# A change to a kernel

A Trainium2 kernel in raw Bass for eight cores. Each change is traced through the code before it is run; then its result is given, and at the end why.

## The inputs

From the reference program:

~~~python
D_MODEL = 1024
BATCH = 8
SEQ = 2048
DEPTH = 2
HEAD_DIM = 64
A_HEADS = 4
DILATED_PATTERNS = ((128, 1), (512, 4), (2048, 16))
WIN_BLOCK = 64
B_HEADS = 8
MLA_Q_LORA = 384
MLA_KV_LORA = 256
MLA_NOPE = 64
MLA_ROPE = 32
MLA_V = 64
ROPE_THETA = 10000.0
C_HEADS = 4
DIFF_QK = 32
DIFF_V = 64
D_FF = 2816
QUERY_BLOCK = 128
EPS = 1e-6
NEG_INF = -1e30
A_COLS = 3 * A_HEADS * HEAD_DIM
B_COLS = MLA_Q_LORA + MLA_KV_LORA + MLA_ROPE
C_COLS = 2 * (C_HEADS * 2 * DIFF_QK) + C_HEADS * DIFF_V
N_IN = A_COLS + B_COLS + C_COLS
D_MIX = A_HEADS * HEAD_DIM + B_HEADS * MLA_V + C_HEADS * DIFF_V
def setup_inputs(seed: int = 0) -> dict:
    key = jax.random.key(seed)
    ks = iter(jax.random.split(key, 32))
    f32 = jnp.float32
    def dense(shape, fan_in):
        return jax.random.normal(next(ks), shape, f32) * (fan_in ** -0.5)
    def gain(shape):
        return 1.0 + 0.02 * jax.random.normal(next(ks), shape, f32)
    return {
        "x": jax.random.normal(next(ks), (BATCH, SEQ, D_MODEL), f32),
        "positions": jnp.broadcast_to(jnp.arange(SEQ, dtype=jnp.int32), (BATCH, SEQ)),
        "ffn1_norm": gain((DEPTH, D_MODEL)),
        "ffn1_w_gate": dense((DEPTH, D_MODEL, D_FF), D_MODEL),
        "ffn1_w_up": dense((DEPTH, D_MODEL, D_FF), D_MODEL),
        "ffn1_w_down": dense((DEPTH, D_FF, D_MODEL), D_FF),
        "mix_norm": gain((DEPTH, D_MODEL)),
        "w_in": dense((DEPTH, D_MODEL, N_IN), D_MODEL),
        "mla_q_norm": gain((DEPTH, MLA_Q_LORA)),
        "mla_w_uq": dense((DEPTH, MLA_Q_LORA, B_HEADS * (MLA_NOPE + MLA_ROPE)), MLA_Q_LORA),
        "mla_kv_norm": gain((DEPTH, MLA_KV_LORA)),
        "mla_w_ukv": dense((DEPTH, MLA_KV_LORA, B_HEADS * (MLA_NOPE + MLA_V)), MLA_KV_LORA),
        "diff_lambda_q1": 0.1 * jax.random.normal(next(ks), (DEPTH, DIFF_QK), f32),
        "diff_lambda_k1": 0.1 * jax.random.normal(next(ks), (DEPTH, DIFF_QK), f32),
        "diff_lambda_q2": 0.1 * jax.random.normal(next(ks), (DEPTH, DIFF_QK), f32),
        "diff_lambda_k2": 0.1 * jax.random.normal(next(ks), (DEPTH, DIFF_QK), f32),
        "diff_head_norm": gain((DEPTH, DIFF_V)),
        "w_out": dense((DEPTH, D_MIX, D_MODEL), D_MIX),
        "ffn2_norm": gain((DEPTH, D_MODEL)),
        "ffn2_w_gate": dense((DEPTH, D_MODEL, D_FF), D_MODEL),
        "ffn2_w_up": dense((DEPTH, D_MODEL, D_FF), D_MODEL),
        "ffn2_w_down": dense((DEPTH, D_FF, D_MODEL), D_FF),
        "final_norm": gain((D_MODEL,)),
    }
~~~

## The kernel

This version passes the check below. Parts that the changes do not touch are left out, as marked.

~~~python
import math
import collections
import contextlib
import numpy as np
import ml_dtypes
import concourse.bass as bass
import concourse.mybir as mybir
from concourse.bass_utils import run_bass_kernel_spmd
F32 = mybir.dt.float32
BF16 = mybir.dt.bfloat16
F16 = mybir.dt.float16
I32 = mybir.dt.int32
# ... lines 13 to 22 left out
LAG = 3
CB = 1440
def _host_consts():
# ... lines 26 to 32 left out
    cmask = c.astype(ml_dtypes.bfloat16)
# ... lines 34 to 68 left out
class Tally:
    def __init__(self):
        self.count, self.mark, self.dry, self.sem = {}, {}, True, {}
        self.slot, self.freed = collections.defaultdict(int), set()
    def up(self, name, key, by=1):
        c = self.count[name] = self.count.get(name, 0) + by
        if self.dry:
            assert (name, key) not in self.mark, (name, key)
            self.mark[(name, key)] = c
        assert self.mark[(name, key)] == c, (name, key)
        return self.sem.get(name), by
    def free(self, s, key):
        assert self.dry or self.slot[key] == s
        self.freed.add(key)
        return self.sem.get("free%d" % s), 1
    def dma(self, name, key):
        return self.up(name, key, 16)
    def at(self, name, key):
        return 1 if self.dry else self.mark[(name, key)]
# ... lines 88 to 94 left out
        self.e, self.T, self.seen = e, T, {}
    def wait_ge(self, name, value):
        if value > self.seen.get(name, 0):
            if not self.T.dry:
                self.e.wait_ge(self.T.sem[name], value)
            self.seen[name] = value
class Slots:
    def __init__(self, T):
        self.T, self.i, self.prev, self.n = T, 0, {}, [0] * 4
    def take(self, key, s=None):
# ... lines 105 to 107 left out
        before = self.prev.get(s)
        self.prev[s] = key
        self.T.slot[key] = s
# ... lines 111 to 115 left out
def layout(arena_ap, ps, dr, out):
    t = L()
    t.dr, t.out, t.ps = dr, out, ps
    t.SL = [ps[:, i * 1024:(i + 1) * 1024] for i in range(4)]
    A = Arena(arena_ap, ARENA_WORDS)
    t.xT = A.alloc(8 * S * 4, F32).rearrange("p (c t) -> p c t", c=8)
    t.cst = A.alloc(384 * 4, F32)
    t.ones = A.alloc(128 * 2, BF16)
    t.ident = A.alloc(128 * 4, F32)
    t.col = {}
# ... lines 126 to 132 left out
        t.col[name] = n
# ... lines 134 to 143 left out
    t.diagA = z(140, 512 * 2, F16)
# ... lines 145 to 158 left out
    t.mixed = z(32, 8 * S * 2, BF16).rearrange("p (c t) -> p c t", c=8)
    t.cmask = z(56, 4096 * 2, BF16)
    t.wst = [z(128 + 6 * i, 8 * 384 * 2, BF16) for i in range(2)]
    t.PT = [z(120 + 2 * i, 1024 * 2, BF16) for i in range(4)]
# ... lines 163 to 166 left out
    t.k = [z(100 + 4 * i, S * 2, BF16) for i in range(2)]
    t.sqb = [z(92 + 2 * i, 1024 * 2, BF16) for i in range(3)]
    t.accB = z(108, 1024 * 4, F32)
    t.bcB = z(112, 1024 * 4, F32)
    t.wukv = z(116, 2 * 1024 * 2, BF16).rearrange("p (c f) -> p c f", c=2)
    t.wqc = t.wst[1].rearrange("p (c h e) -> p c h e", c=3, h=8)
    t.qA = [z(64 + 4 * i, S * 2, BF16) for i in range(2)]
    t.kA = [z(72 + 4 * i, S * 2, BF16) for i in range(2)]
    t.vA = z(80, 16 * 384 * 2, BF16).rearrange("p (k r e) -> p k r e", k=16, r=2)
    t.qC = [z(92 + 4 * i, S * 2, BF16) for i in range(2)]
# ... lines 177 to 182 stand in the diff
    t.sqC = z(136, 512 * 2, BF16)
    t.rsn = z(137, 512 * 4, F32)
    t.diagC = z(139, 512 * 2, F16)
    t.wout = z(64, 8 * D * 2, BF16).rearrange("p (c f) -> p c f", c=8)
    t.gfin = z(0, D * 4, F32)
    t.yb = [z(4 + 4 * i, D * 4, F32) for i in range(4)]
    t.junk = z(20, D * 4, F32)
    t.ssq = z(24, 16 * 4, F32)
    return t
_MASK = np.asarray(_host_consts()[1]).astype(np.float32)
def b_steps():
    return [(h, qh, kt) for h in range(8) for qh in range(2) for kt in range(16)]
def ac_steps():
    seq, g = [], 0
    for kind, n in (("a", 2), ("c", 4)):
        for qc in range(4):
            kts = list(range(16))
            if kind == "a":
                kts = [kt for kt in kts if _MASK[:, qc * 512 - 128 * kt + 1920:][:, 0:512].any()]
            for u in range(n):
                seq += [(kind, qc, u, kt, g, kt == kts[0], kt == kts[-1]) for kt in kts]
                g += 1
# ... lines 205 to 219 stand in the diff
for _l in range(DEPTH):
    STAGES += [("ffn", _l, 1), ("mix", _l, 0), ("ffn", _l, 2)]
def x_done(m, dc, th):
    l = m // 3
    if m % 3 == 1:
        return ("d", 2 * l, 1, dc, th)
    if m % 3 == 2:
        return ("wo", l, th, dc)
    return ("d", 2 * l - 1, 1, dc, th)
# ... lines 229 to 232 left out
def unit_order(first):
    return [(0, 0), (1, 0), (0, 1), (1, 1)] if first else [(0, 0), (0, 1), (1, 0), (1, 1)]
def sp_program(e, t, T):
    w = Waits(e, T)
    def loadx(tt):
        if tt >= 8:
            s = T.slot[("x", tt - 8)]
# ... lines 240 to 252 left out
    for l in range(DEPTH):
        for name, key, n in (("g1_", "ffn1_norm", 8), ("gm_", "mix_norm", 8), ("g2_", "ffn2_norm", 8),
                             ("gq_", "mla_q_norm", 3), ("gkv_", "mla_kv_norm", 2)):
            if (name, l) != ("g1_", 0):
                e.dma_start(out=cs(t, name + str(l), n), in_=t.dr[key][l].rearrange("(c p) -> p c", p=128),
                            allow_slow_non_contiguous=True).then_inc(*T.dma("cst", (name, l)))
        g64 = t.dr["diff_head_norm"][l].rearrange("(p o) -> p o", o=1)
        gd = t.col["gdh_%d" % l]
        for half in range(2):
            e.dma_start(out=t.cst[64 * half:64 * half + 64, gd:gd + 1], in_=g64,
                        allow_slow_non_contiguous=True).then_inc(*T.dma("cst", ("gdh", l, half)))
        for name, key in (("lq1_", "diff_lambda_q1"), ("lk1_", "diff_lambda_k1"),
                          ("lq2_", "diff_lambda_q2"), ("lk2_", "diff_lambda_k2")):
            e.dma_start(out=cs(t, name + str(l), 32), in_=t.dr[key][l].partition_broadcast(128),
                        allow_slow_non_contiguous=True).then_inc(*T.dma("cst", (name, l)))
    e.dma_start(out=t.diagA, in_=t.dr["c_diag"][:, 0:512]).then_inc(*T.dma("cst", "diagA"))
    e.dma_start(out=t.poski, in_=t.dr["positions"].rearrange("(t p) -> p t", p=128),
                allow_slow_non_contiguous=True).then_inc(*T.dma("cst", "all"))
    w.wait_ge("tab", T.at("tab", "sign"))
    e.dma_start(out=t.dr["i_tab"], in_=t.tab0[64:128, :]).then_inc(*T.dma("tabst", 0))
    for n in range(64):
        w.wait_ge("dist", T.at("dist", n))
        e.dma_start(out=t.dr["i_dist"][n], in_=t.dout[n % 2]).then_inc(*T.dma("dst%d" % (n % 2), n))
    def sums_out(kind, l, g, parts):
        key = ("acc", kind, l, g)
        s = T.slot[key]
        w.wait_ge("free%d" % s, T.at("free%d" % s, key))
        for i, (dst, src) in enumerate(parts):
            e.dma_start(out=dst, in_=src).then_inc(*T.dma("den", key if i == len(parts) - 1 else (key, i)))
        w.wait_ge("rcp", T.at("rcp", key))
        e.dma_start(out=t.dr["i_den"][g % 2].rearrange("(p i) -> p i", i=8), in_=t.den[g % 2]).then_inc(*T.dma("drt", key))
        w.wait_ge("drt", T.at("drt", key))
        if (kind, g) in (("b", 0), ("ac", 0)):
            return
        old = ("acc", kind, l, g - 1)
        w.wait_ge("fin", T.at("fin", old))
    for l in range(DEPTH):
        key = ("d", 2 * l, 1, 7, 1)
        w.wait_ge("full%d" % T.slot[key], T.at("full%d" % T.slot[key], key))
        w.wait_ge("tabst", T.at("tabst", 0))
        e.dma_start(out=t.tab[64:128, :], in_=t.dr["i_tab"]).then_inc(*T.dma("tabld", l))
        e.dma_start(out=t.cmask, in_=t.dr["c_mask"]).then_inc(*T.dma("cmask", l))
        for g in range(16):
            hh = g // 2 % 2
            dn = (1 - hh) * 64
            sums_out("b", l, g, [(t.den[g % 2], t.accB[dn:dn + 1, :])])
            e.dma_start(out=t.bcB[hh * 64:hh * 64 + 64, :], in_=t.dr["i_den"][g % 2].partition_broadcast(64)).then_inc(
                *T.dma("bc", ("acc", "b", l, g)))
        key = ("cv", l, 3)
        w.wait_ge("full%d" % T.slot[key], T.at("full%d" % T.slot[key], key))
        e.dma_start(out=t.diagC, in_=t.dr["c_diag"][:, 512:1024]).then_inc(*T.dma("diagC", l))
        for g in range(24):
# ... lines 305 to 307 left out
            if g < 8:
                sums_out("ac", l, g, [(d[0:64, :], a[64:65, 0:512]), (d[64:128, :], a[0:1, 512:1024])])
                for hh in range(2):
                    key = ("acc", "ac", l, g)
                    e.dma_start(out=t.bc[hh * 64:hh * 64 + 64, 0:512],
                                in_=row[hh * 512:(hh + 1) * 512].partition_broadcast(64)).then_inc(
                                    *T.dma("bc", key if hh else (key, 0)))
            else:
                hh = g % 2
                dn = (1 - hh) * 64
                sums_out("ac", l, g, [(d, a[dn:dn + 1, :])])
                e.dma_start(out=t.bc[hh * 64:hh * 64 + 64, :], in_=row.partition_broadcast(64)).then_inc(
                    *T.dma("bc", ("acc", "ac", l, g)))
    for th in range(2):
        key = ("u", 43, 1, th)
        w.wait_ge("full%d" % T.slot[key], T.at("full%d" % T.slot[key], key))
    e.dma_start(out=t.gfin, in_=t.dr["final_norm"].partition_broadcast(128)).then_inc(*T.dma("gfin", 0))
    for tt in range(16):
        s = T.slot[("y", tt)]
        w.wait_ge("free%d" % s, T.at("free%d" % s, ("y", tt)))
# ... lines 328 to 330 left out
def pool_program(e, t, T):
# ... lines 332 to 342 left out
    def load_dist(l, kind, end=4):
        for qc in range(1 if (kind, end) == ("c", 4) else 0, end):
            for j, last in dist_loads(kind, qc):
                if last is None:
                    w.wait_ge(*full(("cv", l, 3)))
                else:
                    key = ("sc", l, last)
                    w.wait_ge("free%d" % T.slot[key], T.at("free%d" % T.slot[key], key))
# ... lines 351 to 358 left out
    for kind, l, which in STAGES:
# ... lines 360 to 417 left out
def pe_program(e, t, T):
    w = Waits(e, T)
    R = Slots(T)
    st = {"np": 0, "nd": 0, "s": 0}
    def slot(key, s=None):
        s, before = R.take(key, s)
        if before is not None:
            w.wait_ge("free%d" % s, T.at("free%d" % s, before))
        return s
    def freed(key):
        s = T.slot[key]
        w.wait_ge("free%d" % s, T.at("free%d" % s, key))
# ... lines 430 to 445 left out
    def ffn(l, which):
# ... lines 447 to 449 left out
        for g, (f0, nfc) in enumerate(GROUPS):
            for p in range(nfc // 2):
# ... lines 452 to 455 left out
                first = g == 0 and p == 0
                for j, th in unit_order(first):
# ... lines 458 to 461 left out
                    for g_, nm in ((0, "g"), (1, "u")):
                        key = (nm, n_, j, th)
                        s = slot(key)
                        for c in range(8):
                            w.wait_ge("h", T.at("h", (m, th, c)))
                            for n in range(2):
                                tq = th * 2 + n
# ... lines 469 to 474 left out
            for dc in range(8):
                b = st["nd"] % 3
                w.wait_ge("wd%d" % b, T.at("wd%d" % b, st["nd"]))
# ... lines 478 to 497 left out
    def proj(key, m, wv, c0, th):
        s = slot(key)
        for c in range(8):
            w.wait_ge("h", T.at("h", (m, th, c)))
            for n in range(2):
                tq = th * 2 + n
# ... lines 504 to 528 left out
    def prep(l, h, u):
# ... lines 530 to 544 left out
        else:
            for kk in range(8):
                kt = (u - 8) * 8 + kk
# ... lines 548 to 551 left out
    def group_b(l):
        w.wait_ge("wb", T.at("wb", (l, "ukv")))
        w.wait_ge("wst1", T.at("wst1", (l, 3)))
        for key in (("cq", l, 1, 2), ("ckv", l, 1, 1)):
# ... lines 556 to 559 left out
        for i in range(256 + 2):
            if i < 256:
                h, qh, kt = B_SEQ[i]
# ... lines 563 to 573 left out
            if i >= 2:
                h, qh, kt = B_SEQ[i - 2]
# ... lines 576 to 583 left out
                ins.then_inc(*T.up("pv", ("b", l, i - 2)))
    def project_ac(l):
        m = 3 * l + 1
        R.i = 0
        for i, kind in ((4, "a"), (6, "c")):
            wv = piece(l, i, 384)
            for j, (nm, p) in enumerate((("q", 0), ("q", 1), ("k", 0))):
# ... lines 591 to 594 left out
                proj(("pj", l, kind + "k", 1, th), m, wv, 0, th)
            for k4 in range(4):
                key = (kind + "v", l, k4)
                s = slot(key)
                for kk in range(4):
                    kt = k4 * 4 + kk
                    for c in range(8):
                        ins = e.matmul(t.SL[s][:, kk * 256:(kk + 1) * 256], t.hT[:, c, kt * 128:(kt + 1) * 128],
                                       wv[:, c, 128:384], start=(c == 0), stop=(c == 7))
                ins.then_inc(*T.up("full%d" % s, key))
# ... lines 605 to 612 stand in the diff
                    for th in range(2):
                        freed(("pj", l, kind + nm, p, th))
            for k4 in range(4):
                freed((kind + "v", l, k4))
# ... lines 617 to 671 stand in the diff
        w.wait_ge("mixed", T.at("mixed", (l, 1, 1)))
        for k in range(16):
            th, dc = k // 8, k % 8
            if k == 5:
                s = slot(("nss", l, 3, 1), 3)
                head_sums(l, 3, 1, s)
            if k == 8:
                w.wait_ge("mixed", T.at("mixed", (l, 3, 1)))
            if k == 15:
                ss(m, 13)
            key = ("wo", l, th, dc)
            s = slot(key, k % 2)
            for c in range(8):
                for n in range(2):
                    ins = e.matmul(t.SL[s][:, n * 512:(n + 1) * 512], t.wout[:, c, dc * 128:(dc + 1) * 128],
                                   t.mixed[:, c, th * 1024 + n * 512:th * 1024 + (n + 1) * 512], start=(c == 0), stop=(c == 7))
# ... lines 688 to 693 left out
    transposes(0, 8)
    w.wait_ge("ones", T.at("ones", 0))
    for k in range(8):
        ss(0, k)
    for kind, l, which in STAGES:
        if kind == "ffn":
            ffn(l, which)
            continue
        R.i = 0
# ... lines 703 to 709 stand in the diff
        for c in range(8):
            freed(("d", 3, 1, c, tt // 8))
            ins = e.transpose(t.SL[s][:, c * 128:(c + 1) * 128], t.xT[:, c, tt * 128:(tt + 1) * 128], t.ident)
        ins.then_inc(*T.up("full%d" % s, ("y", tt)))
def act_program(e, t, T):
    w = Waits(e, T)
    st = {"np": 0, "k": 0}
    c_eps = cs(t, "rc", 1, 3)
    def full(key):
        s = T.slot[key]
        return s, "full%d" % s, T.at("full%d" % s, key)
    def freed(key):
        s = T.slot[key]
        w.wait_ge("free%d" % s, T.at("free%d" % s, key))
    def load(lo, hi):
        for tt in range(lo, hi):
            s, nm, v = full(("x", tt))
            w.wait_ge(nm, v)
            e.copy(t.xT[:, :, tt * 128:(tt + 1) * 128], t.SL[s].rearrange("p (c t) -> p c t", c=8)).then_inc(
                *T.free(s, ("x", tt)))
    def square(m, k):
# ... lines 731 to 736 left out
        if k >= 4:
            old = norm_items(m)[k - 4]
            w.wait_ge("ssd", T.at("ssd", (m,) + old))
        e.activation(t.sq[k % 4], t.xT[:, dc, th * 1024:(th + 1) * 1024], AF.Square).then_inc(*T.up("sq", (m, dc, th)))
    def scale(m, th):
        key = ("n", m, th)
# ... lines 743 to 745 left out
        e.activation(t.rs[:, tsl], t.SL[s], AF.Ln, bias=c_eps, scale=1.0 / D).then_inc(*T.free(s, key))
        freed(key)
        e.activation(t.rs[:, tsl], t.rs[:, tsl], AF.Exp, scale=-0.5).then_inc(*T.up("rs", (m, th)))
# ... lines 749 to 752 left out
    def ffn(l, which):
        f = 2 * l + which - 1
        m = 3 * l + (0 if which == 1 else 2)
        for g, (f0, nfc) in enumerate(GROUPS):
            for p in range(nfc // 2):
                n_ = st["np"]
                st["np"] += 1
                first = g == 0 and p == 0
                for j, th in unit_order(first):
                    if m == 0 and first and (j, th) == (0, 1):
# ... lines 763 to 767 left out
                        for l_ in range(DEPTH):
                            for nm in ("t1_", "t2_"):
                                e.activation(cs(t, nm + str(l_)), cs(t, nm + str(l_)), AF.Exp).then_inc(
# ... lines 771 to 779 left out
                    e.activation(t.sg[k % 2], t.SL[s], AF.Silu).then_inc(*T.free(s, key))
# ... lines 781 to 784 left out
    def latents(l):
        for nm, nchunk, nfeat in (("cq", 3, 384.0), ("ckv", 2, 256.0)):
            for th in range(2):
                for ci in range(nchunk):
                    s, sem, v = full((nm, l, th, ci))
                    w.wait_ge(sem, v)
                    old = (nm + "ss", l, 0) if th else (("cqss", l, 1) if nm == "ckv" else None)
                    if old:
                        w.wait_ge("full%d" % T.slot[old], T.at("full%d" % T.slot[old], old))
                    e.activation(t.sqb[ci], t.SL[s], AF.Square).then_inc(*T.up("lsq", (nm, l, th, ci)))
# ... lines 795 to 797 left out
                old = (nm, l, 0, nchunk - 1) if th else (("cq", l, 1, 2) if nm == "ckv" else None)
                if old:
                    freed(old)
                e.activation(t.bcB, t.SL[s], AF.Ln, bias=c_eps, scale=1.0 / nfeat).then_inc(*T.free(s, key))
                freed(key)
                e.activation(t.bcB, t.bcB, AF.Exp, scale=-0.5).then_inc(*T.up("lrs", (nm, l, th)))
    def group_b(l):
        for i in range(256):
            s, nm, v = full(("sb", l, i))
            w.wait_ge(nm, v)
            if i >= 4:
                w.wait_ge("pv", T.at("pv", ("b", l, i - 4)))
            e.activation(t.PT[i % 4], t.SL[s], AF.Exp).then_inc(*T.free(s, ("sb", l, i)))
    def project_ac(l):
        for kind, scl, q, k, v_ in (("a", 0.125, t.qA, t.kA, t.vA), ("c", 32.0 ** -0.5, t.qC, t.kC, t.vC)):
            for nm, p in (("q", 0), ("q", 1), ("k", 0), ("k", 1)):
                for th in range(2):
# ... lines 815 to 818 left out
                    e.activation(dst, t.SL[s], AF.Copy, scale=scl if nm == "q" else 1.0).then_inc(*T.free(s, key))
            w.wait_ge("vm", T.at("vm", (kind, l)))
            for k4 in range(4):
# ... lines 822 to 824 left out
                src = t.SL[s].rearrange("p (k r h e) -> p k r h e", k=4, r=2, h=2)
                for hv in range(2):
                    ins = e.copy(v_[:, k4 * 4:(k4 + 1) * 4, :, hv * 128:hv * 128 + 64], src[:, :, :, hv, :])
                ins.then_inc(*T.free(s, key))
    def head_scale(l, qc, p):
        key = ("nss", l, qc, p)
        s, sem, v = full(key)
        w.wait_ge(sem, v)
        e.activation(t.rsn, t.SL[s][:, 0:512], AF.Ln, bias=c_eps, scale=1.0 / 64.0).then_inc(*T.free(s, key))
# ... lines 834 to 840 stand in the diff
            if on_dve(i):
# ... lines 842 to 851 stand in the diff
            square(m, k)
            if k == 8:
                scale(m, 0)
            if k == 4:
                head_scale(l, 3, 1)
        square(m, 15)
        scale(m, 1)
    w.wait_ge("rc", T.at("rc", 0))
    load(0, 8)
# ... lines 861 to 865 left out
    for kind, l, which in STAGES:
        if kind == "ffn":
            ffn(l, which)
            continue
# ... lines 870 to 874 left out
    for tt in range(16):
# ... lines 876 to 880 left out
        e.activation(t.junk, t.SL[s], AF.Square, accum_out=sq_).then_inc(*T.up("ysq", tt))
        w.wait_ge("ysq", T.at("ysq", tt))
        e.activation(sq_, sq_, AF.Sqrt, bias=c_eps, scale=1.0 / D).then_inc(*T.up("yrt", tt))
def dve_program(e, t, T):
    w = Waits(e, T)
    st = {"np": 0, "k": 0}
# ... lines 887 to 890 left out
    def freed(key):
        s = T.slot[key]
        w.wait_ge("free%d" % s, T.at("free%d" % s, key))
    def tables():
# ... lines 895 to 899 left out
        for i in range(2):
            e.tensor_scalar(t.pqf[i], t.posi0[:, i * 1024:(i + 1) * 1024], 2.0 ** -10, None, ALU.mult).then_inc(
# ... lines 902 to 904 left out
        e.tensor_scalar(tab, tmp, rc[0], rc[2], ALU.mult, ALU.add).then_inc(*T.up("tab", 1))
        w.wait_ge("tab", T.at("tab", 1))
        e.tensor_scalar(pi_, tab, 1.0 / TWO_PI, None, ALU.mult).then_inc(*T.up("tab", 2))
# ... lines 908 to 910 left out
        e.scalar_tensor_tensor(tab, tmp, -TWO_PI, tab, ALU.mult, ALU.add).then_inc(*T.up("tab", 4))
        w.wait_ge("tab", T.at("tab", 4))
        e.tensor_scalar(tmp, tab, math.pi, -TWO_PI, ALU.is_gt, ALU.mult).then_inc(*T.up("tab", "gt"))
        w.wait_ge("tab", T.at("tab", "gt"))
        e.tensor_tensor(tab, tab, tmp, ALU.add).then_inc(*T.up("tab", 5))
        w.wait_ge("tab", T.at("tab", 5))
        e.tensor_scalar(tab, tab, -math.pi, math.pi, ALU.max, ALU.min).then_inc(*T.up("tab", 6))
    def distances(lo, hi):
        for n in range(lo, hi):
            qc, kt = n // 16, n % 16
            if n >= 2:
                w.wait_ge("dst%d" % (n % 2), T.at("dst%d" % (n % 2), n - 2))
            if n:
                w.wait_ge("dist", T.at("dist", n - 1))
# ... lines 925 to 927 left out
            e.scalar_tensor_tensor(t.dout[n % 2], t.ddif, -1.0, t.ddif, ALU.mult, ALU.max).then_inc(*T.up("dist", n))
    def table_signs():
        w.wait_ge("sin", T.at("sin", 0))
        e.tensor_scalar(t.tab0[64:128, :], t.tab0[64:128, :], t.cst[64:128, t.col["rc"] + 1:t.col["rc"] + 2], None,
                        ALU.mult).then_inc(*T.up("tab", "sign"))
    def lambdas():
        w.wait_ge("cst", T.at("cst", "all"))
        e.tensor_scalar(t.posk, t.poski, 2.0 ** -10, None, ALU.mult).then_inc(*T.up("posk", 0))
        last = None
        for l in range(DEPTH):
            for a, b, nm in (("lq1_", "lk1_", "t1_"), ("lq2_", "lk2_", "t2_")):
                if last:
                    w.wait_ge("lam", T.at("lam", last))
                e.tensor_tensor(t.lam, cs(t, a + str(l), 32), cs(t, b + str(l), 32), ALU.mult).then_inc(
# ... lines 942 to 944 left out
                last = (nm, l)
    def lambdas_end():
        for l in range(DEPTH):
# ... lines 948 to 951 left out
            e.tensor_scalar(cs(t, "gc_%d" % l), cs(t, "gdh_%d" % l), 1.0 - li, None, ALU.mult).then_inc(
                *T.up("lam", ("gc", l)))
    def norm(m, th):
# ... lines 955 to 957 left out
        for c in range(8):
            if m:
                freed(x_done(m, c, th))
            e.scalar_tensor_tensor(t.hT[:, c, tsl], t.xT[:, c, tsl], cs(t, gname, 1, c), t.rs[:, tsl],
                                   ALU.mult, ALU.mult).then_inc(*T.up("h", (m, th, c)))
    def ffn(l, which):
        f = 2 * l + which - 1
        m = 3 * l + (0 if which == 1 else 2)
        for g, (f0, nfc) in enumerate(GROUPS):
            for p in range(nfc // 2):
                n_ = st["np"]
                st["np"] += 1
                first = g == 0 and p == 0
# ... lines 971 to 974 left out
                for j, th in unit_order(first):
# ... lines 976 to 985 left out
                    e.tensor_tensor(t.aT[:, 2 * p + j, th * 1024:(th + 1) * 1024], t.sg[k % 2], t.SL[s],
                                    ALU.mult).then_inc(*T.free(s, key))
# ... lines 988 to 992 left out
            for dc in range(8):
                for th in range(2):
# ... lines 995 to 999 left out
                    e.scalar_tensor_tensor(xs, t.SL[s], 0.5, xs, ALU.mult, ALU.add).then_inc(*T.free(s, key))
# ... lines 1001 to 1003 left out
    def latents(l):
        for nm, nchunk, dst in (("cq", 3, t.cqn), ("ckv", 2, t.ckvn)):
            for th in range(2):
                w.wait_ge("lrs", T.at("lrs", (nm, l, th)))
                for ci in range(nchunk):
                    key = (nm, l, th, ci)
                    s = full(key)
                    e.scalar_tensor_tensor(dst[:, ci, th * 1024:(th + 1) * 1024], t.SL[s],
                                           cs(t, ("gq_%d" if nm == "cq" else "gkv_%d") % l, 1, ci), t.bcB,
                                           ALU.mult, ALU.mult).then_inc(*T.free(s, key))
        w.wait_ge("tabld", T.at("tabld", l))
        ra, rb = t.tab[0:32, 0:1024], t.tab[0:32, 1024:2048]
        for th in range(2):
# ... lines 1017 to 1020 left out
            e.tensor_tensor(rb, t.SL[s][96:128, :], t.tab[96:128, tsl], ALU.mult).then_inc(*T.free(s, key))
            freed(key)
            for i in range(2):
                e.tensor_tensor(t.k[i][64:96, tsl], ra, rb, ALU.add).then_inc(
                    *T.up("krope", (l, th) if i else (l, th, 0)))
            w.wait_ge("krope", T.at("krope", (l, th)))
    def evict(l, h, u):
# ... lines 1028 to 1032 left out
        if u < 4:
            sc = 96.0 ** -0.5
# ... lines 1035 to 1043 left out
            e.scalar_tensor_tensor(rb, o[96:128, :], sc, t.tab[96:128, tsl], ALU.mult, ALU.mult).then_inc(*done)
            w.wait_ge("pev", T.at("pev", (l, h, u)))
            e.tensor_tensor(t.q[h % 2][64:96, tsl], ra, rb, ALU.add).then_inc(*T.up("qr", (l, h, u)))
# ... lines 1047 to 1053 left out
    def recip(kind, l, g):
        key = ("acc", kind, l, g)
        w.wait_ge("den", T.at("den", key))
        e.reciprocal(t.den[g % 2], t.den[g % 2]).then_inc(*T.up("rcp", key))
    def group_b(l):
# ... lines 1059 to 1063 left out
        for i in range(256 + 14):
            if i < 256 and i // 32 < 7 and i % 32 - 1 in UNIT_AT:
                evict(l, i // 32 + 1, UNIT_AT[i % 32 - 1])
            if i >= 18 and i % 16 == 2:
                g = i // 16 - 1
                key = ("acc", "b", l, g)
                w.wait_ge("pv", T.at("pv", ("b", l, 16 * g + 15)))
                if g:
                    w.wait_ge("fin", T.at("fin", ("acc", "b", l, g - 1)))
                e.tensor_copy(t.accB, t.SL[2 + g % 2]).then_inc(*T.free(2 + g % 2, key))
            if i >= 18 and i % 16 == 5:
                recip("b", l, i // 16 - 1)
            if i >= 18 and i % 16 == 12:
                g = i // 16 - 1
                h, qh = g // 2, g % 2
                nr = slice(h % 2 * 64, h % 2 * 64 + 64)
                key = ("acc", "b", l, g)
                w.wait_ge("bc", T.at("bc", key))
                e.tensor_tensor(t.mixed[nr, 2 + h // 2, qh * 1024:(qh + 1) * 1024], t.accB[nr, :], t.bcB[nr, :],
                                ALU.mult).then_inc(*T.up("fin", key))
    def ones_v(kind, l, v):
# ... lines 1085 to 1134 stand in the diff
                w.wait_ge("dld%d" % (kt // 4), T.at("dld%d" % (kt // 4), (l, kind, qc)))
                v = t.SL[s].rearrange("p (m q) -> p m q", m=2)
# ... lines 1137 to 1160 stand in the diff
            xs = t.xT[:, dc, th * 1024:(th + 1) * 1024]
            s = full(key)
            e.tensor_tensor(xs, t.SL[s], xs, ALU.add).then_inc(*T.free(s, key))
    e.memset(t.ones, 1.0).then_inc(*T.up("ones", 0))
    e.memset(t.blk, 0.0).then_inc(*T.up("blk", 0))
    w.wait_ge("blk", T.at("blk", 0))
    for hh in range(2):
        ins = e.memset(t.blk[hh * 64:hh * 64 + 64, hh * 64:hh * 64 + 64], 1.0)
    ins.then_inc(*T.up("blk", 1))
    tables()
    w.wait_ge("g10", T.at("g10", 0))
    for tt in range(4, 8):
        freed(("x", tt))
    norm(0, 0)
    for kind, l, which in STAGES:
        if kind == "ffn":
            ffn(l, which)
            continue
        latents(l)
        group_b(l)
        w.wait_ge("pv", T.at("pv", ("b", l, 255)))
        ones_v("a", l, t.vA)
        w.wait_ge("fin", T.at("fin", ("acc", "b", l, 15)))
# ... lines 1184 to 1189 left out
    for tt in range(16):
# ... lines 1191 to 1197 left out
        e.scalar_tensor_tensor(t.yb[tt % 4], t.SL[s], sq_, t.gfin, ALU.mult, ALU.mult).then_inc(
            *T.free(s, ("y", tt)))
def build():
# ... lines 1201 to 1213 left out
    with contextlib.ExitStack() as es:
# ... lines 1215 to 1217 left out
        T = Tally()
        for _ in range(2):
# ... lines 1220 to 1224 left out
        T.slot = dict(T.slot)
        T.dry, T.count = False, {}
        for name in names:
            T.sem[name] = es.enter_context(nc.semaphore("s_" + name))
        with nc.Block() as block:
            @block.tensor
            def _(e):
                pe_program(e, t, T)
            @block.scalar
            def _(e):
                act_program(e, t, T)
            @block.vector
            def _(e):
                dve_program(e, t, T)
            @block.gpsimd
            def _(e):
                pool_program(e, t, T)
            @block.sync
            def _(e):
                sp_program(e, t, T)
    return nc
def kernel(**inputs):
    ident, cmask, rc, diag = _host_consts()
# ... lines 1248 to 1263 left out
~~~

## The check

Each version is built for the chip and then run in the instruction-level simulator with its race detector on. The run must end, and the outputs must be finite and agree with the reference within bounds. A version can fail by a data race, a semaphore race, a deadlock, NaN or inf, wrong values, a read of memory that it has not written, or a refusal by the build. The simulator fills memory that was never written with NaN and refuses most reads of bytes that still belong to an earlier tile.

## Change 1, to the kernel above

~~~diff
--- before.py
+++ after.py
@@ -177,6 +177,7 @@
     t.kC = [z(100 + 4 * i, S * 2, BF16) for i in range(2)]
     t.vC = z(108, 16 * 384 * 2, BF16).rearrange("p (k r e) -> p k r e", k=16, r=2)
     t.dist = z(0, 16 * 512 * 2, F16).rearrange("p (k q) -> p k q", k=16)
+    t.PT += [z(28 + 2 * i, 1024 * 2, BF16) for i in range(2)]
     t.acc = [z(16 + 4 * i, 1024 * 4, F32) for i in range(2)]
     t.bc = z(24, 1024 * 4, F32)
     t.oC = z(90, 512 * 4, F32)
@@ -205,15 +206,20 @@
     return seq
 B_SEQ, AC_SEQ = b_steps(), ac_steps()
 AC_END = {x[4]: i for i, x in enumerate(AC_SEQ) if x[6]}
+ENDS = {i: g for g, i in AC_END.items()}
 AC_N = len(AC_SEQ)
 UNIT_AT = {4: 0, 6: 1, 9: 2, 11: 3, 13: 4, 20: 5, 22: 6, 25: 7, 27: 8, 29: 9}
 def dist_loads(kind, qc):
     first = min(i for i, x in enumerate(AC_SEQ) if x[:2] == (kind, qc))
     need = sorted({x[3] // 4 for x in AC_SEQ if x[:2] == (kind, qc)})
     return [(j, max([i for i in range(first) if AC_SEQ[i][3] // 4 == j], default=None)) for j in need]
+C0 = next(i for i, x in enumerate(AC_SEQ) if x[0] == "c")
+NSS_AT = {AC_END[g] + 25: g for g in range(9, 22, 2)}
 def on_dve(i):
-    kind, _, u, kt = AC_SEQ[i][:4]
-    return kind == "c" and kt in ((3, 8, 13) if u == 0 else (1, 3, 5, 8, 10, 12, 14))
+    return i >= C0 and (i - C0) % 2 == 1
+def pair_of(g):
+    _, qc, u = AC_SEQ[AC_END[g]][:3]
+    return qc, u // 2
 def cs(t, name, n=1, off=0):
     return t.cst[:, t.col[name] + off:t.col[name] + off + n]
 STAGES = []
@@ -605,8 +611,7 @@
     def head_sums(l, qc, p, s):
         w.wait_ge("sqc", T.at("sqc", (l, qc, p)))
         e.matmul(t.SL[s][:, 0:512], t.blk, t.sqC, start=True, stop=True).then_inc(*T.up("full%d" % s, ("nss", l, qc, p)))
-    def group_ac(l):
-        nss = {AC_END[g] + 18: (AC_SEQ[AC_END[g]][1], AC_SEQ[AC_END[g]][2] // 2) for g in range(9, 23, 2)}
+    def group_a(l):
         for kind in ("a", "c"):
             for nm in ("q", "k"):
                 for p in range(2):
@@ -617,55 +622,75 @@
             w.wait_ge("vm", T.at("vm", (kind, l)))
         w.wait_ge("cst", T.at("cst", "all"))
         st["s"] = 0
-        for i in range(AC_N + LAG):
-            if i < AC_N:
+        for i in range(C0 + LAG):
+            if i < C0:
                 kind, qc, u, kt, g, first, last = AC_SEQ[i]
                 key = ("sc", l, i)
                 s = slot(key, st["s"] % 3)
                 st["s"] += 1
-                banks = [t.SL[s][:, 0:512], t.SL[s][:, 512:1024]]
                 tk, tq = slice(kt * 128, (kt + 1) * 128), slice(qc * 512, (qc + 1) * 512)
-                if kind == "a":
-                    for hh in range(2):
-                        r = slice(hh * 64, hh * 64 + 64)
-                        e.matmul(banks[hh], t.kA[u][r, tk], t.qA[u][r, tq], start=True, stop=False)
-                    w.wait_ge("dld%d" % (kt // 4), T.at("dld%d" % (kt // 4), (l, "a", qc)))
-                    for hh in range(2):
-                        h = 2 * u + hh
-                        ins = e.matmul(banks[hh], t.diagA[:, h * 128:(h + 1) * 128], t.dist[:, kt, :], start=False, stop=True)
-                else:
-                    dve = on_dve(i)
-                    for mp in range(2):
-                        r0 = u % 2 * 64 + mp * 32
-                        r = slice(r0, r0 + 32)
-                        ins = e.matmul(banks[mp], t.kC[u // 2][r, tk], t.qC[u // 2][r, tq], start=True, stop=dve)
-                    if not dve:
-                        w.wait_ge("diagC", T.at("diagC", l))
-                        w.wait_ge("dld%d" % (kt // 4), T.at("dld%d" % (kt // 4), (l, "c", qc)))
-                        for mp in range(2):
-                            ins = e.matmul(banks[mp], t.diagC[:, u * 128:(u + 1) * 128], t.dist[:, kt, :], start=False, stop=True)
+                for hh in range(2):
+                    r = slice(hh * 64, hh * 64 + 64)
+                    e.matmul(t.SL[s][:, hh * 512:(hh + 1) * 512], t.kA[u][r, tk], t.qA[u][r, tq], start=True, stop=False)
+                w.wait_ge("dld%d" % (kt // 4), T.at("dld%d" % (kt // 4), (l, "a", qc)))
+                for hh in range(2):
+                    h = 2 * u + hh
+                    ins = e.matmul(t.SL[s][:, hh * 512:(hh + 1) * 512], t.diagA[:, h * 128:(h + 1) * 128], t.dist[:, kt, :],
+                                   start=False, stop=True)
                 ins.then_inc(*T.up("full%d" % s, key))
-            if i in nss:
-                qc, p = nss[i]
-                s = slot(("nss", l, qc, p), st["s"] % 3)
-                st["s"] += 1
-                head_sums(l, qc, p, s)
             if i >= LAG:
                 kind, qc, u, kt, g, first, last = AC_SEQ[i - LAG]
                 if first:
                     slot(("acc", "ac", l, g), 3)
-                if kind == "a":
-                    w.wait_ge("msk", T.at("msk", (l, i - LAG)))
-                else:
-                    freed(("sc", l, i - LAG))
-                pt = t.PT[(i - LAG) % 4]
+                w.wait_ge("msk", T.at("msk", (l, i - LAG)))
                 for n in range(2):
-                    if kind == "a":
-                        v = t.vA[:, kt, u, n * 64:n * 64 + 128]
-                    else:
-                        v = t.vC[:, kt, u // 2, u % 2 * 64:u % 2 * 64 + 128]
-                    ins = e.matmul(t.SL[3][:, n * 512:(n + 1) * 512], v, pt[:, n * 512:(n + 1) * 512], start=first, stop=last)
+                    ins = e.matmul(t.SL[3][:, n * 512:(n + 1) * 512], t.vA[:, kt, u, n * 64:n * 64 + 128],
+                                   t.PT[(i - LAG) % 6][:, n * 512:(n + 1) * 512], start=first, stop=last)
                 ins.then_inc(*T.up("pv", ("ac", l, i - LAG)))
+    def group_c(l):
+        w.wait_ge("diagC", T.at("diagC", l))
+        def scores(i, s, start):
+            _, qc, u, kt = AC_SEQ[i][:4]
+            for mp in range(2):
+                r0 = u % 2 * 64 + mp * 32
+                r = slice(r0, r0 + 32)
+                ins = e.matmul(t.SL[s][:, mp * 512:(mp + 1) * 512], t.kC[u // 2][r, kt * 128:(kt + 1) * 128],
+                               t.qC[u // 2][r, qc * 512:(qc + 1) * 512], start=start, stop=True)
+            ins.then_inc(*T.up("full%d" % s, ("sc", l, i)))
+        for i in range(C0, AC_N + 4, 2):
+            if i < AC_N:
+                kind, qc, u, kt = AC_SEQ[i][:4]
+                s = slot(("sc", l, i), st["s"] % 3)
+                w.wait_ge("dld%d" % (kt // 4), T.at("dld%d" % (kt // 4), (l, "c", qc)))
+                for mp in range(2):
+                    e.matmul(t.SL[s][:, mp * 512:(mp + 1) * 512], t.diagC[:, u * 128:(u + 1) * 128], t.dist[:, kt, :],
+                             start=True, stop=False)
+                scores(i, s, False)
+                s = slot(("sc", l, i + 1), (st["s"] + 1) % 3)
+                scores(i + 1, s, True)
+                st["s"] += 2
+            if i in NSS_AT:
+                s = slot(("nss", l) + pair_of(NSS_AT[i]), st["s"] % 3)
+                st["s"] += 1
+                head_sums(l, *pair_of(NSS_AT[i]), s)
+            behind = [j for j in (i - 4, i - 3) if C0 <= j < AC_N]
+            for j in behind:
+                freed(("sc", l, j))
+            for mp in range(2):
+                for j in behind:
+                    _, qc, u, kt, g, first, last = AC_SEQ[j]
+                    if first and mp == 0:
+                        if g > 8:
+                            w.wait_ge("half", T.at("half", ("acc", "ac", l, g - 1)))
+                        else:
+                            freed(("acc", "ac", l, g - 1))
+                    if first and mp == 1:
+                        slot(("acc", "ac", l, g), 3)
+                    ins = e.matmul(t.SL[3][:, mp * 512:(mp + 1) * 512],
+                                   t.vC[:, kt, u // 2, u % 2 * 64:u % 2 * 64 + 128],
+                                   t.PT[j % 6][:, mp * 512:(mp + 1) * 512], start=first, stop=last)
+                    if mp == 1:
+                        ins.then_inc(*T.up("pv", ("ac", l, j)))
     def w_out(l):
         m = 3 * l + 2
         w.wait_ge("wout", T.at("wout", l))
@@ -703,7 +728,8 @@
         latents(l)
         group_b(l)
         project_ac(l)
-        group_ac(l)
+        group_a(l)
+        group_c(l)
         w_out(l)
     for tt in range(16):
         s = slot(("y", tt))
@@ -834,7 +860,6 @@
         freed(key)
         e.activation(t.rsn, t.rsn, AF.Exp, scale=-0.5).then_inc(*T.up("nrs", (l, qc, p)))
     def group_ac(l):
-        nss = {AC_END[g] + 18: (AC_SEQ[AC_END[g]][1], AC_SEQ[AC_END[g]][2] // 2) for g in range(9, 23, 2)}
         for i in range(AC_N):
             key = ("sc", l, i)
             s, nm, v = full(key)
@@ -842,10 +867,11 @@
                 w.wait_ge("bias", T.at("bias", (l, i)))
             else:
                 w.wait_ge(nm, v)
-            w.wait_ge("pv", T.at("pv", ("ac", l, i - 4) if i >= 4 else ("b", l, 252 + i)))
-            e.activation(t.PT[i % 4], t.SL[s], AF.Exp).then_inc(*T.free(s, key))
-            if i in nss:
-                head_scale(l, *nss[i])
+            if i >= 6:
+                w.wait_ge("pv", T.at("pv", ("ac", l, i - 6)))
+            e.activation(t.PT[i % 6], t.SL[s], AF.Exp).then_inc(*T.free(s, key))
+            if i - 1 in NSS_AT:
+                head_scale(l, *pair_of(NSS_AT[i - 1]))
     def w_out(l):
         m = 3 * l + 2
         for k in range(15):
@@ -1085,50 +1111,65 @@
         for p in range(2):
             ins = e.memset(v[:, :, p, 64:128], 1.0)
         ins.then_inc(*T.up("vm", (kind, l)))
-    def final(l, g):
+    def final_a(l, g):
         kind, qc, u = AC_SEQ[AC_END[g]][:3]
         key = ("acc", "ac", l, g)
         a = t.acc[g % 2]
         w.wait_ge("bc", T.at("bc", key))
-        if kind == "a":
-            for hh in range(2):
-                nr = slice(hh * 64, hh * 64 + 64)
-                ins = e.tensor_tensor(t.mixed[nr, u, qc * 512:(qc + 1) * 512], a[nr, hh * 512:(hh + 1) * 512],
-                                      t.bc[nr, 0:512], ALU.mult)
-            ins.then_inc(*T.up("fin", key))
-            return
-        nr = slice(u % 2 * 64, u % 2 * 64 + 64)
-        e.tensor_tensor(a[nr, :], a[nr, :], t.bc[nr, :], ALU.mult).then_inc(*T.up("fin", key))
-        w.wait_ge("fin", T.at("fin", key))
-        if g >= 10 and g % 2 == 0:
-            old = AC_SEQ[AC_END[g - 1]]
-            w.wait_ge("mixed", T.at("mixed", (l, old[1], old[2] // 2)))
-        e.scalar_tensor_tensor(t.oC[nr, :], a[nr, 512:1024], t.cst[nr, t.col["nlam_%d" % l]:t.col["nlam_%d" % l] + 1],
-                               a[nr, 0:512], ALU.mult, ALU.add).then_inc(*T.up("osum", (l, g)))
-        if u % 2:
+        for hh in range(2):
+            nr = slice(hh * 64, hh * 64 + 64)
+            ins = e.tensor_tensor(t.mixed[nr, u, qc * 512:(qc + 1) * 512], a[nr, hh * 512:(hh + 1) * 512],
+                                  t.bc[nr, 0:512], ALU.mult)
+        ins.then_inc(*T.up("fin", key))
+    def final_c(l, g, step):
+        key = ("acc", "ac", l, g)
+        qc, p = pair_of(g)
+        nr = slice(g % 2 * 64, g % 2 * 64 + 64)
+        a, bc = t.acc[g % 2][nr, :], t.bc[nr, :]
+        if step == 0:
+            w.wait_ge("bc", T.at("bc", key))
+            e.tensor_tensor(a[:, 0:512], a[:, 0:512], bc[:, 0:512], ALU.mult)
+        elif step == 1:
+            e.scalar_tensor_tensor(a[:, 512:1024], a[:, 512:1024], t.cst[nr, t.col["nlam_%d" % l]:t.col["nlam_%d" % l] + 1],
+                                   bc[:, 512:1024], ALU.mult, ALU.mult).then_inc(*T.up("fin", key))
+        elif step == 2:
+            w.wait_ge("fin", T.at("fin", key))
+            if g >= 10 and g % 2 == 0:
+                w.wait_ge("mixed", T.at("mixed", (l,) + pair_of(g - 1)))
+            e.tensor_tensor(t.oC[nr, :], a[:, 0:512], a[:, 512:1024], ALU.add).then_inc(*T.up("osum", (l, g)))
+        else:
             w.wait_ge("osum", T.at("osum", (l, g)))
-            e.tensor_tensor(t.sqC, t.oC, t.oC, ALU.mult).then_inc(*T.up("sqc", (l, qc, u // 2)))
+            e.tensor_tensor(t.sqC, t.oC, t.oC, ALU.mult).then_inc(*T.up("sqc", (l, qc, p)))
     def head_norm(l, qc, p):
         w.wait_ge("nrs", T.at("nrs", (l, qc, p)))
         e.scalar_tensor_tensor(t.mixed[:, 6 + p, qc * 512:(qc + 1) * 512], t.oC, cs(t, "gc_%d" % l), t.rsn,
                                ALU.mult, ALU.mult).then_inc(*T.up("mixed", (l, qc, p)))
+    def copy_acc(l, g, half):
+        key = ("acc", "ac", l, g)
+        if half != 1:
+            if g >= 2:
+                old = ("fin", ("acc", "ac", l, g - 2)) if g < 10 else ("osum", (l, g - 2))
+                w.wait_ge(old[0], T.at(*old))
+            w.wait_ge("pv", T.at("pv", ("ac", l, AC_END[g])))
+        cols = slice(0, 1024) if half is None else slice(half * 512, half * 512 + 512)
+        ins = e.tensor_copy(t.acc[g % 2][:, cols], t.SL[3][:, cols])
+        if half == 0:
+            ins.then_inc(*T.up("half", key))
+        else:
+            ins.then_inc(*T.free(3, key))
     def group_ac(l):
-        copy = {AC_END[g] + 4: g for g in range(24)}
-        rcp = {AC_END[g] + 8: g for g in range(23)}
-        fin = {AC_END[g] + 15: g for g in range(23)}
-        hn = {AC_END[g] + 21: (AC_SEQ[AC_END[g]][1], AC_SEQ[AC_END[g]][2] // 2) for g in range(9, 23, 2)}
+        def ended(i, ago, lo, hi):
+            g = ENDS.get(i - ago)
+            return g if g is not None and lo <= g < hi else None
         w.wait_ge("cmask", T.at("cmask", l))
         for i in range(AC_N + 5):
-            if i in copy:
-                g = copy[i]
-                key = ("acc", "ac", l, g)
-                w.wait_ge("pv", T.at("pv", ("ac", l, AC_END[g])))
-                if g >= 2:
-                    old = ("fin", ("acc", "ac", l, g - 2)) if g < 10 else ("osum", (l, g - 2))
-                    w.wait_ge(old[0], T.at(*old))
-                e.tensor_copy(t.acc[g % 2], t.SL[3]).then_inc(*T.free(3, key))
-            if i in rcp:
-                recip("ac", l, rcp[i])
+            if 2 <= i < C0 + 2:
+                kind, qc, u, kt = AC_SEQ[i - 2][:4]
+                freed(("sc", l, i - 2))
+                pt = t.PT[(i - 2) % 6].rearrange("p (h q) -> p h q", h=2)
+                j0 = qc * 512 - 128 * kt + 1920
+                e.tensor_tensor(pt, pt, t.cmask[:, j0:j0 + 512].unsqueeze(1).broadcast_to([128, 2, 512]),
+                                ALU.mult).then_inc(*T.up("msk", (l, i - 2)))
             if i < AC_N and on_dve(i):
                 kind, qc, u, kt = AC_SEQ[i][:4]
                 s = full(("sc", l, i))
@@ -1137,24 +1178,30 @@
                 e.scalar_tensor_tensor(v, t.dist[:, kt, :].unsqueeze(1).broadcast_to([128, 2, 512]),
                                        -1024.0 * 2.0 ** (-(2 * u + 2)), v, ALU.mult, ALU.add).then_inc(
                                            *T.up("bias", (l, i)))
-            if 3 <= i < AC_N + 3 and AC_SEQ[i - 3][0] == "a":
-                kind, qc, u, kt = AC_SEQ[i - 3][:4]
-                freed(("sc", l, i - 3))
-                pt = t.PT[(i - 3) % 4].rearrange("p (h q) -> p h q", h=2)
-                j0 = qc * 512 - 128 * kt + 1920
-                e.tensor_tensor(pt, pt, t.cmask[:, j0:j0 + 512].unsqueeze(1).broadcast_to([128, 2, 512]),
-                                ALU.mult).then_inc(*T.up("msk", (l, i - 3)))
-            if i in fin:
-                final(l, fin[i])
-            if i in hn:
-                head_norm(l, *hn[i])
+            if (g := ended(i, 4, 0, 8)) is not None:
+                copy_acc(l, g, None)
+            if (g := ended(i, 9, 0, 23)) is not None:
+                recip("ac", l, g)
+            if (g := ended(i, 15, 0, 8)) is not None:
+                final_a(l, g)
+            if (g := ended(i, 4, 8, 24)) is not None:
+                for half in range(2):
+                    copy_acc(l, g, half)
+            for step in range(3):
+                if (g := ended(i, 15 + 2 * step, 8, 23)) is not None:
+                    final_c(l, g, step)
+            if (g := ended(i, 23, 8, 22)) is not None and g % 2:
+                final_c(l, g, 3)
+            if (g := ended(i, 29, 8, 22)) is not None and g % 2:
+                head_norm(l, *pair_of(g))
     def w_out(l):
         for k in range(16):
             th, dc = k // 8, k % 8
             if k == 1:
                 recip("ac", l, 23)
             if k == 3:
-                final(l, 23)
+                for step in range(4):
+                    final_c(l, 23, step)
             if k == 6:
                 head_norm(l, 3, 1)
             key = ("wo", l, th, dc)
~~~

### Trace

1. Hunks in order.
   - `t.PT` gains two 2 KiB tiles at z 28 and z 30.
   - `ENDS`, `C0`, `NSS_AT` and `pair_of` are new. `on_dve` becomes every odd offset from `C0`.
   - PE: `group_ac` splits into `group_a` (PT index mod 6) and `group_c`. The latter works in pairs, puts diag matmuls before the scores, lags four, and waits on a new semaphore `half` for slot 3.
   - ACT: PT mod 6, a wait on `pv` i-6, the old wait on B's `pv` gone, `head_scale` one step after `NSS_AT`.
   - DVE: `final` splits into `final_a` and four-step `final_c`; `copy_acc` copies halves for c; mask lag goes from 3 to 2; new offsets.

2. New PT bytes: who else holds z 28..32? `dist` is 0..16, `acc` 16..24, `bc` 24..28, and `mixed` starts at 32. Each new tile is 1024*2 = 2048 bytes, so they end exactly at 32. The line placing `hT` is left out. It is 32 KiB and stays live through B while 64 and up are in use, and the first dist load waits on `("cv", l, 3)`, which suggests it lies there. ACT first writes `PT[4]` at i = 4 after `full` of score 4, which PE issues after every projection. The Trainium skill's tensor-engine page says matmuls complete in program order, so earlier `hT` reads are over. The later `hT` writes by DVE follow `copy_acc(23)`, which waits for the last `pv`.

3. Removed wait on `("b", l, 252 + i)`: can ACT overwrite PT[0..3] while B reads? ACT's first exp waits for `full` of `("sc", l, 0)`. PE issues it after B's last pv, so the same completion order closes this.

4. PT reuse for i >= 6: `pv` of i-6 covers the read, and in the a part PE waits `msk` before that pv, so DVE's in-place mask is covered too. In c, PE waits `freed(("sc", l, j))` before reading PT[j % 6].

5. PE pairs and slots. Each c unit has 16 steps, so units begin at even offsets and a pair never straddles two units. First trip i = C0: scores C0 and C0+1, `behind` empty. At C0+4, `behind` is (C0, C0+1). The last trips are AC_N (AC_N-4, AC_N-3) and AC_N+2 (AC_N-2, AC_N-1); all pvs are issued. At step i the slots need scores i-3 and i-2 freed. Exp i-2 needs pv i-8, done at step i-4. Exp i-3 also needs DVE's bias at iteration i-3. No cycle there.

6. Accumulation in a pair: diag `start=True, stop=False` into both banks, then `scores(i, s, False)` adds. The odd score uses `start=True` and DVE adds the bias. Each group owns its bank, so `first_mm` clears nothing else. The 32-row score tiles of mp 0 and mp 1 go to different banks, and the diag matmul before them uses all rows. In slot 3 the order is mp 0 for j, j+1, then mp 1; `first` occurs only on j and `last` only on j+1. Values agree.

7. Half release: may PE write bank 0 of slot 3 while DVE still reads? PE waits `half` of g-1, incremented by the copy of columns 0:512, one 2 KiB bank. DVE may then be reading columns 512:1024, another bank, which the PSUM page allows. The mp 1 write follows `slot(("acc", "ac", l, g), 3)`, which waits for `free3` of g-1, on the second copy. For g = 8, `freed(("acc", "ac", l, 7))` covers the whole copy. pv of the last j is incremented at mp 1, after both banks are written, so `copy_acc` starts late enough.

8. DVE order around an ending E (odd offset). At E+4 bias E+4 runs first; PE issues that score at step E+3, needing E+1 and E+2 freed, both possible. PE then issues pv E in that same step, so `copy_acc` proceeds. For g = 7, E = C0-1: the copy falls at C0+3, while PE needs it at C0+4's pv, after scores C0+4 and C0+5, which need only frees of C0+1 and C0+2.

9. Head norm, E = AC_END[9]. `final_c` step 3 at E+23 raises `sqc`. PE at E+25 issues two scores, then takes a slot whose earlier owner is score E+24. DVE's bias E+24 comes after step 3, and ACT needs pv E+18, issued at step E+21. ACT runs `head_scale` after exp E+26; bias E+26 follows `recip` of g+1 at E+25. That needs `den`, whose SP chain waits `fin` of g-1, already up. `head_norm` at E+29 waits `nrs`. The nss slot is next taken at step E+29, after ACT frees it. E+25 is an even offset, so PE's stride of 2 hits it.

10. `final_c` data. Step 0 has no increment; is step 2's read of `a[:, 0:512]` ordered? Step 1 is a later instruction on the same engine, and its `fin` is waited for. The PSUM page calls VectorE's queue strict FIFO, and its semaphore updates fire on instruction completion, so `fin` also stands for step 0. The vector page's stale read concerns a missing semaphore, and here one is waited on. The product a2*nlam*bc2 plus a1*bc1 equals the old formula. `fin` now comes after both reads of `bc`, so SP may overwrite `bc`.

11. Reuse of `acc`, `oC`, `sqC`, `rsn`. `copy_acc` of g waits `osum` of g-2 (E[g-2]+19 against E[g]+4 = E[g-2]+36), or `fin` for g < 10. Even g waits `mixed` before writing `oC`: E9+35 against `head_norm` at E9+29. `rsn` is rewritten only after a `sqc` which DVE raises after the previous `head_norm`. `sqC` is rewritten only after `nrs`, which follows the nss matmul.

12. Dist. DVE now reads it on all odd steps. Its `dld` wait stands before the bias, and the pool's reload waits for ACT's free of the last user. ACT waits `bias` or `full` for every step, in order, so both DVE and PE reads precede that free.

13. Mask lag 2: DVE waits for exp i-2 before bias i. PE at step i waits only for `msk` i-3, so no cycle. Its last mask, C0-1, is at i = C0+1, before the bias waiting on group c.

14. Tail. g = 22: step 0 at AC_N-2, step 1 at AC_N, step 2 at AC_N+2, inside `range(AC_N + 5)`; copy 23 at AC_N+3. g = 21's `head_norm` is at AC_N-4. `w_out` does recip 23, then the four steps, then the norm; PE's nss at k = 5 uses slot 3 after 23 is freed.

15. Operand rules: `a` and `bc` use the same `nr`, hence one start quadrant; the PSUM copies write SBUF; bias takes one PSUM input as before. The collection of semaphore names (with `half`) and some pool waits are in left-out lines.

16. Weighing: every suspicion traced here closes. The riskiest new access is PE's early write to bank 0 of slot 3 during DVE's second copy, closed by `w.wait_ge("half", T.at("half", ("acc", "ac", l, g - 1)))` together with the bank split. What remains is hidden lines. The forecast is a pass.

Verdict before the run: it passes the check (chance of passing: 86 in 100).

### Result

The version passed the check. It also gave the right result on a Trainium2 chip.

## Why change 1 passed

A near version deadlocked:

~~~text
DeadlockException: Deadlock detected!
simulate(): machine quiescent with 5 timeline(s) still parked — deadlock:
  Core 0: DVE waits for PE, PE waits for DVE.
  Core 0: DVE is stuck at I-26813 (EventSemaphore, just before kernel.py:1181): s_full2 (Sem102) is 77 and must be >= 78. PE I-6094 (Matmult, kernel.py:655) would add 1, but comes 15 instructions after I-6079, where PE is stuck; 308 more instructions would add to it.
  Core 0: PE is stuck at I-6079 (EventSemaphore, just before kernel.py:645): s_msk (Sem131) is 110 and must be >= 111. DVE I-26817 (TensorTensor, kernel.py:1189) would add 1, but comes 4 instructions after I-26813, where DVE is stuck; 113 more instructions would add to it.
[cut]
~~~

From that version to this one (the hunks that bear on the fault; 6 others are left out):

~~~diff
--- before.py
+++ after.py
@@ -1156,22 +1159,16 @@
             ins.then_inc(*T.free(3, key))
     def group_ac(l):
-        acts = collections.defaultdict(list)
-        for g in range(24):
-            end = AC_END[g]
-            if g < 8:
-                acts[end + 4].append(("copy", g, None))
-                acts[end + 8].append(("recip", g, 0))
-                acts[end + 15].append(("final_a", g, 0))
-                continue
-            acts[end + 3].append(("copy", g, 0))
-            acts[end + 4].append(("copy", g, 1))
-            if g < 23:
-                acts[end + 8].append(("recip", g, 0))
-                for step in range(3 + g % 2):
-                    acts[end + 14 + 2 * step + step // 3 * 2].append(("final_c", g, step))
-                if g % 2:
-                    acts[end + 29].append(("head_norm", g, 0))
+        def ended(i, ago, lo, hi):
+            g = ENDS.get(i - ago)
+            return g if g is not None and lo <= g < hi else None
         w.wait_ge("cmask", T.at("cmask", l))
         for i in range(AC_N + 5):
+            if 2 <= i < C0 + 2:
+                kind, qc, u, kt = AC_SEQ[i - 2][:4]
+                freed(("sc", l, i - 2))
+                pt = t.PT[(i - 2) % 6].rearrange("p (h q) -> p h q", h=2)
+                j0 = qc * 512 - 128 * kt + 1920
+                e.tensor_tensor(pt, pt, t.cmask[:, j0:j0 + 512].unsqueeze(1).broadcast_to([128, 2, 512]),
+                                ALU.mult).then_inc(*T.up("msk", (l, i - 2)))
             if i < AC_N and on_dve(i):
                 kind, qc, u, kt = AC_SEQ[i][:4]
@@ -1182,22 +1179,20 @@
                                        -1024.0 * 2.0 ** (-(2 * u + 2)), v, ALU.mult, ALU.add).then_inc(
                                            *T.up("bias", (l, i)))
-            if 3 <= i < AC_N + 3 and AC_SEQ[i - 3][0] == "a":
-                kind, qc, u, kt = AC_SEQ[i - 3][:4]
-                freed(("sc", l, i - 3))
-                pt = t.PT[(i - 3) % 4].rearrange("p (h q) -> p h q", h=2)
-                j0 = qc * 512 - 128 * kt + 1920
-                e.tensor_tensor(pt, pt, t.cmask[:, j0:j0 + 512].unsqueeze(1).broadcast_to([128, 2, 512]),
-                                ALU.mult).then_inc(*T.up("msk", (l, i - 3)))
-            for what, g, step in acts[i]:
-                if what == "copy":
-                    copy_acc(l, g, step)
-                elif what == "recip":
-                    recip("ac", l, g)
-                elif what == "final_a":
-                    final_a(l, g)
-                elif what == "final_c":
+            if (g := ended(i, 4, 0, 8)) is not None:
+                copy_acc(l, g, None)
+            if (g := ended(i, 9, 0, 23)) is not None:
+                recip("ac", l, g)
+            if (g := ended(i, 15, 0, 8)) is not None:
+                final_a(l, g)
+            if (g := ended(i, 4, 8, 24)) is not None:
+                for half in range(2):
+                    copy_acc(l, g, half)
+            for step in range(3):
+                if (g := ended(i, 15 + 2 * step, 8, 23)) is not None:
                     final_c(l, g, step)
-                else:
-                    head_norm(l, *pair_of(g))
+            if (g := ended(i, 23, 8, 22)) is not None and g % 2:
+                final_c(l, g, 3)
+            if (g := ended(i, 29, 8, 22)) is not None and g % 2:
+                head_norm(l, *pair_of(g))
     def w_out(l):
         for k in range(16):
~~~

It could most easily have broken where group a hands over to group c. PE's `group_a` issues no c score and ends by waiting `msk` for steps C0-2 and C0-1. DVE's first bias, at i = C0+1, waits for score C0+1, which PE issues only in `group_c`. Both masks must therefore precede that bias in DVE's program.

They do: `if 2 <= i < C0 + 2:` stands before the bias, so mask C0-2 comes at i = C0 and mask C0-1 at C0+1.

The near version put the mask after the bias, three steps behind, so mask C0-2 stood behind bias C0+1. The message says this: DVE needs `s_full2` 78, PE needs `s_msk` 111, and I-26817 would supply that one, four instructions past I-26813. 113 further increments make 224, or 112 per layer; the 111th is step 110 = C0-2.

The old kernel also masked late. There the first bias was at C0+3 (`(3, 8, 13) if u == 0`), after the last mask at C0+2, and its single PE loop issued score C0+1 before waiting for mask C0-2.

The rule comes from the code and the message: each engine program runs in order, so a wait holds every later increment.

The trace in hindsight. The deciding step is 13: "Its last mask, C0-1, is at i = C0+1, before the bias waiting on group c" is the ordering that the near version lacked. Step 16 instead called the early write to bank 0 riskiest; step 7 closes that soundly.

Step 8 is false in "needing E+1 and E+2 freed": at step E+3 the two score slots were last held by E and E+1, by step 5's own i-3 and i-2. Its conclusion stands. Step 5's i-3 and i-2 are themselves not general: the slot that a head sum takes at E+25 shifts the rotation, so step E+27 needs E+25 and E+26 freed. Exp E+26 needs only bias E+26 and pv E+20, which PE issues at step E+23, so there is still no cycle.

Step 2 leans on left-out lines for where `hT` lies, step 15 for the semaphore names and pool waits. The pass settles these doubts for the simulator; the chip run reports a right result.

To carry over. When one engine's loop is split into phases while its partner keeps a lagged single loop, list at the boundary which increments the first phase still awaits, and check that the partner issues them before its first wait on the second phase.
